# A change to a kernel

A Trainium2 kernel in raw Bass. Each change is traced through the code before it is run; then its result is given, and at the end why.

## The inputs

From the reference program:

~~~python
D_MODEL = 1024
BATCH = 1
SEQ = 256
DEPTH = 2
GRID_W = 64
CTX_LEN = 256
HEAD_DIM = 64
D_CONV = 512
CONV_K = 31
NA_HEADS = 8
NA_MAX_ROWS = 8
NA_COLS = 16
WA_HEADS = 8
WA_KV_HEADS = 2
WA_WINDOW = 128
WA_BLOCK = 128
ROPE_BASE = 10000.0
EPS = 1e-6
D_NA = NA_HEADS * HEAD_DIM
D_WA = WA_HEADS * HEAD_DIM
D_WA_KV = WA_KV_HEADS * HEAD_DIM
SPLIT_SIZES = (2 * D_CONV, D_CONV, D_NA, D_NA, D_NA, D_NA, D_WA, D_WA_KV, D_WA_KV, D_WA, 3 * D_MODEL)
D_IN = sum(SPLIT_SIZES)
SPLIT_POINTS = tuple(int(v) for v in np.cumsum(SPLIT_SIZES)[:-1])
SPLIT_STARTS = (0,) + SPLIT_POINTS
NSA_HEADS = 8
NSA_GROUPS = 2
CMP_BLOCK = 32
CMP_STRIDE = 16
CMP_HIDDEN = 256
SEL_BLOCK = 64
SEL_TOPK = 8
NSA_WINDOW = 512
SWA_HEADS = 8
SWA_GROUPS = 2
SWA_WINDOW = 128
FOX_HEADS = 8
FOX_GATE_BIAS = 3.0
Q_BLOCK = 128
REL_BUCKETS = 32
REL_MAX_DIST = 128
D_FF = 2816
N_BRANCH = 3
LN_EPS = 1e-5
DN_ALPHA = (2 * DEPTH) ** 0.25
DN_BETA = (8 * DEPTH) ** -0.25
W_A = NSA_HEADS * HEAD_DIM
def setup_inputs(seed=0):
    out = dict(first_inputs(seed))
    for name, value in second_inputs(seed + 1).items():
        if name != "x":
            out[name + "_2"] = value
    return out
def setup_inputs(seed=0):
    import zlib
    import numpy as np
    out = dict(_drawn_inputs(seed))
    spreads = {}
    factors = {'ctx': 3.548,
     'norm_g': 8.0,
     'b_ada': 5.718,
     'conv_b': 8.0,
     'cln_g': 8.0,
     'cln_b': 8.0,
     'na_q_norm': 8.0,
     'na_k_norm': 8.0,
     'na_rpb': 8.0,
     'wa_q_norm': 8.0,
     'wa_k_norm': 8.0,
     'wa_sink': 8.0,
     'cmp_pe_k_2': 8.0,
     'cmp_pe_v_2': 7.578,
     'cmp_k_w1_2': 3.358,
     'cmp_k_w2_2': 3.446,
     'swa_sinks_2': 8.0,
     'fox_b_f_2': 64.0,
     'b_gate_2': 64.0}
    for name, (base, spread) in spreads.items():
        noise = np.random.default_rng([zlib.crc32(name.encode()), seed]).standard_normal(out[name].shape)
        drawn = base * np.exp(spread * noise) if base else spread * noise
        out[name] = jnp.asarray(drawn.astype(out[name].dtype))
    for name, factor in factors.items():
        out[name] = (out[name] * factor).astype(out[name].dtype)
    return out
~~~

## The kernel

This version passes the check below. Parts that the changes do not touch are left out, as marked.

~~~python
from contextlib import ExitStack
import numpy as np
import concourse.bass as bass
from concourse import mybir
F32 = mybir.dt.float32
F32R = mybir.dt.float32r
ALU = mybir.AluOpType
ACT = mybir.ActivationFunctionType
AX = mybir.AxisListType
P = 128
D = 1024
KT = D // P
S = 256
DEPTH = 2
DH = 64
# ... lines 16 to 22 left out
CB = 16
HALF = CB * P // 2
RING = 4
NC_CMP = 15
CMP_T = 32
# ... lines 28 to 31 left out
A_VAL, A_GATE_IN, A_GATE, NQ, NK, NV, N_GATE, WQ, WK, WV, W_GATE, MERGE = (
    0, 512, 1024, 1536, 2048, 2560, 3072, 3584, 4096, 4224, 4352, 4864)
QA = 0
KCMP, VCMP, KSLC, VSLC, KWIN, VWIN = (512 + 128 * i for i in range(6))
GA = 1280
QB, KB, VB = 1304, 1816, 1944
# ... lines 38 to 44 stand in the diff
FFN_UP_CHUNKS = FT
FFN_DOWN_CHUNKS = FT // 2
MIX_CHUNKS = 15
CMP_CHUNKS = 4
CHUNKS1 = ADA_CHUNKS + GLU_CHUNKS + QKV_CHUNKS + 3 * (GATE_CHUNKS + MERGE_CHUNKS) + OUT_CHUNKS
# ... lines 50 to 63 left out
RUN = 5 * 31 + GRID_W
# ... lines 65 to 74 left out
        self.sem, self.n = sem, 0
def build(nc, wstream, xT, ctxT, cT, consts, vecs, rpb, rel, out):
    ctx = ExitStack()
    with ctx:
        names = {}
        def sb(name, shape, dt=F32, stack=ctx, side="left"):
            names[name] = names.get(name, 0) + 1
            if names[name] > 1:
                name = f"{name}_{names[name]}"
            return stack.enter_context(nc.sbuf_tensor(name, shape, dt, side=side))
# ... lines 85 to 87 left out
        w_hi = sb("w_hi", [P, 2, CB * P], F32R)
        w_lo = sb("w_lo", [P, 2, CB * P], F32R)
        x = sb("x", [P, KT, 2 * S])
        sb("half_line", [P, HALF_LINE])
        x_hi = sb("x_hi", [P, KT, 2 * S], F32R)
        x_lo = sb("x_lo", [P, KT, 2 * S], F32R)
# ... lines 94 to 98 left out
        def const(name, rows=P):
            a, b = CONSTS[name]
            return cst[0:rows, a:b]
# ... lines 102 to 107 left out
        chunk_done = count("chunk_done")
        acc_free = count("acc_free")
# ... lines 110 to 124 left out
        upper = count("upper")
# ... lines 126 to 131 left out
        cosined = count("cosined")
        finished = count("finished")
        stored = count("stored")
# ... lines 135 to 140 stand in the diff
            c = g0[0] + s + RING
            sp.wait_ge(split_done.sem, 2 * (c - RING + 1) + 4 * i)
            sp.wait_ge(landed[c % 2].sem, 16 * (c // 2 + i))
            sp.dma_start(ring[:, (c + 2 * i) % RING, :], wstream[c + 2 * i]).then_inc(landed[c % 2].sem, 16)
        def round_next(act, i, s):
            c = g0[0] + s + 1
            act.wait_ge(landed[c % 2].sem, 16 * (c // 2 + i + 1))
            if c > 1 or not isinstance(i, int) or i:
                act.wait_ge(chunk_done.sem, c - 1 + 2 * i)
            for half in range(2):
# ... lines 151 to 156 stand in the diff
            for half in range(2):
                rest_half(dve, c, i, half)
# ... lines 159 to 164 stand in the diff
            pairs = n // 2
            if pairs >= 4:
                lead = 0 if g0[0] else 1
# ... lines 168 to 181 left out
        def acc(s, n, at=0):
            a = 2048 * ((g0[0] + s) % 2) + at
            return psum[:, a:a + n]
        def pe_half(pe, i, s, half):
            pe.wait_ge(split_done.sem, 2 * (g0[0] + s) + 1 + half + 4 * i)
        def pe_acc(pe, i, s):
            c = g0[0] + s
            if c > 1 or not isinstance(i, int) or i:
                pe.wait_ge(acc_free.sem, c - 1 + 2 * i)
        def three(pe, o, w_cols, c, hi, lo, first, last):
            pe.matmul(o, w_hi[:, c, w_cols], hi, start=first, stop=False)
            pe.matmul(o, w_hi[:, c, w_cols], lo, start=False, stop=False)
            return pe.matmul(o, w_lo[:, c, w_cols], hi, start=False, stop=last)
        def pe_columns(pe, i, s, hi, lo, tok, kt=KT, before=None):
# ... lines 196 to 206 left out
            mm.then_inc(chunk_done.sem, 1)
        def pe_side_by_side(pe, hi, lo, before, tok=S):
            pe_acc(pe, 0, 0)
            pe_half(pe, 0, 0, 1)
            for k in range(KT):
                before(k)
                for m in range(2):
                    mm = three(pe, acc(0, tok, m * 512), slice((m * KT + k) * P, (m * KT + k + 1) * P), g0[0] % 2,
                               hi(k), lo(k), k == 0, k == KT - 1)
            mm.then_inc(chunk_done.sem, 1)
        def pe_rows(pe, i, s, tok, cols):
            pe_acc(pe, i, s)
            c = (g0[0] + s) % 2
            for t in range(tok // P):
                for k in range(KT):
                    if t == 0 and k % (KT // 2) == 0:
# ... lines 223 to 228 stand in the diff
                    mm = pe.matmul(o, hi, w_lo[:, c, w], start=False, stop=k == KT - 1)
            mm.then_inc(chunk_done.sem, 1)
        def pe_stacked(pe, i, s, o, both, first, last):
            c = (g0[0] + s) % 2
            for k in range(KT):
                if k % (KT // 2) == 0:
                    pe_half(pe, i, s, 2 * k // KT)
# ... lines 236 to 238 left out
            mm.then_inc(chunk_done.sem, 1)
# ... lines 240 to 243 left out
        def start_stage(c_in):
            with nc.Block() as block:
# ... lines 246 to 252 left out
                def _(act):
                    act.dma_start(c_in[:], cT).then_inc(loaded.sem, 16)
                    act.wait_ge(landed[0].sem, 16)
                    for half in range(2):
                        h = slice(half * HALF, (half + 1) * HALF)
                        act.activation(w_hi[:, 0, h], ring[:, 0, h], ACT.Copy).then_inc(hi_done.sem, 1)
# ... lines 259 to 261 left out
                def _(dve):
                    for half in range(2):
                        h = slice(half * HALF, (half + 1) * HALF)
                        dve.wait_ge(hi_done.sem, 1 + half)
                        dve.tensor_tensor(w_lo[:, 0, h], ring[:, 0, h], w_hi[:, 0, h].bitcast(F32),
                                          ALU.subtract).then_inc(split_done.sem, 1)
            step.n, loaded.n = 1, 16
        def mod_stage(mod, rows, layer, scratch, tables):
            b, r0, s0, lb = step.n, rooted.n, scaled_x.n, loaded.n
            b_ada = par(layer, "b_ada")
            with nc.Block() as block:
# ... lines 273 to 287 left out
                def _(act):
                    inverse_root(act, psum[:, 1024:1024 + 2 * S], rs[:], eps_col, r0)
                    if layer == 0:
                        act.wait_ge(read.sem, read.n + 1)
                        act.activation(tables[2][:], psum[0:2 * HEADS, 2048:2048 + 511], ACT.Copy).then_inc(read.sem, 1)
                @block.vector
                def _(dve):
# ... lines 295 to 304 left out
                    dve.tensor_tensor(mod[:], v[:, :, 2:4], mod[:], ALU.add).then_inc(step.sem, 1)
# ... lines 306 to 309 left out
                    dve.wait_ge(rooted.sem, r0 + 2)
                    for k in range(KT):
                        dve.tensor_tensor(scratch(k), x[:, k, :], rs[:], ALU.mult).then_inc(scaled_x.sem, 1)
# ... lines 313 to 396 left out
        def inverse_root(act, mean_square, rs, eps, done):
            act.activation(rs, mean_square, ACT.Ln, bias=eps).then_inc(rooted.sem, 1)
            act.wait_ge(rooted.sem, done + 1)
            act.activation(rs, rs, ACT.Exp, scale=-0.5).then_inc(rooted.sem, 1)
# ... lines 401 to 403 left out
        def model_norm(mod, scales, scratch):
            m0, u0, l0, s0 = mixed.n, upper.n, lower.n, scaled_x.n
# ... lines 406 to 467 left out
        def layer_norm(layer, which):
            gains, biases = par(layer, f"ln{which}_g"), par(layer, f"ln{which}_b")
            r0, s0, u0, l0 = rooted.n, scaled_x.n, upper.n, lower.n
# ... lines 471 to 510 left out
        class Attention:
# ... lines 512 to 585 left out
            def dve(self, dve, t):
# ... lines 587 to 630 left out
                if v in self.ends and self.halves:
                    pair = self.steps[v]["pair"]
                    hi, lo = self.dst(pair)
# ... lines 634 to 653 left out
            def act_exp(self, act, t):
# ... lines 655 to 668 left out
                if self.halves and v in self.ends:
                    pair = self.steps[v]["pair"]
                    hi, _lo = self.dst(pair)
                    act.wait_ge(summed.sem, self.at(summed, v))
                    act.activation(hi, self.out(pair)[:, 0:hi.shape[1]], ACT.Copy).then_inc(taken_hi.sem, 1)
        def attention_buffers(st, keys, turned_at=None, side="left"):
# ... lines 675 to 677 left out
        def merge_stage(layer, branches, y, sg, prod, op_hi, op_lo, tok, take_out, halves):
# ... lines 679 to 685 left out
            u0, l0, m0, a0, w0 = upper.n, lower.n, mixed.n, added.n, gpart.n
# ... lines 687 to 702 left out
            b0, c0, q0, r0, s0, f0 = step.n, centred.n, squared.n, rooted.n, scaled_x.n, affine.n
# ... lines 704 to 866 left out
        eps_col, ln_eps_col = consts_small[:, 0:1], consts_small[:, 1:2]
# ... lines 868 to 878 left out
        def block1(layer):
            tok = 2 * S if layer == 0 else S
            sets = tok // S
            with ExitStack() as st:
                conv_out = sb("conv_out", [P, 4, tok], stack=st)
                nq = sb("nq", [P, 4, tok], stack=st)
                wq = sb("wq", [P, 4, tok], stack=st)
                with ExitStack() as st5:
                    nk = sb("nk", [P, 4, 2 * S], stack=st5, side="right")
                    nv = sb("nv", [P, 4, 512], stack=st5, side="right")
                    def scratch_of_x(k):
                        return (nk, nv)[k // 4][:, k % 4, :]
                    with ExitStack() as st2:
                        rows = sb("rows", [4, 3 * D], stack=st2)
# ... lines 893 to 899 left out
                    wk = sb("wk", [P, 2, 2 * S], stack=st5, side="right")
                    wv = rs[:].rearrange("p (a b) -> p a b", a=4)
# ... lines 902 to 934 left out
        def glu_stage(layer, cpad, glu_gate, tok, norm, na_bias):
# ... lines 936 to 940 left out
            with nc.Block() as block:
# ... lines 942 to 950 left out
                def _(pe):
                    hi, lo = model_operand(tok)
                    for j in range(n):
# ... lines 954 to 957 left out
                        if j < 2:
                            pe.wait_ge(loaded.sem, lb + 32)
                            for h in range(4 * j, 4 * j + 4):
                                if h >= 4:
                                    pe.wait_ge(hpart.sem, p0 + h - 3)
                                rows = bass.AP(na_bias.tensor, na_bias.offset + raw + h * RUN,
# ... lines 964 to 968 left out
                def _(act):
                    norm.act(act)
                    for j in range(n):
                        if j:
                            round_next(act, j // 2, j % 2)
                        act.wait_ge(chunk_done.sem, g0[0] + j + 1)
# ... lines 975 to 1021 left out
        class Conv:
# ... lines 1023 to 1029 left out
            def taps(self, dve, first, end):
                sets = self.tok // S
                for c in range(first, end):
# ... lines 1033 to 1036 left out
                    if k == 0:
                        dve.tensor_scalar(o, src, wc, self.b[:, ct:ct + 1], ALU.mult, ALU.add
                                          ).then_inc(conv_step.sem, 1)
                    else:
                        dve.wait_ge(conv_step.sem, self.c0 + c - 3)
                        dve.scalar_tensor_tensor(out=o, in0=src, scalar=wc, in1=o, op0=ALU.mult, op1=ALU.add
                                                 ).then_inc(conv_step.sem, 1)
        def qkv_stage(layer, tok, conv, nq, nk, nv, wq, wk, wv, tmp, st):
# ... lines 1045 to 1071 stand in the diff
                        t = plan[e][1]
                        pe.wait_ge(acc_free.sem, g0[0] + e + 1)
                        if e >= 2:
# ... lines 1075 to 1093 stand in the diff
                            mean_squares(j - 1)
                        if j - 2 in turns:
                            turn(j - 2)
                @block.scalar
                def _(act):
                    for j, (gain, t, o) in enumerate(plan):
# ... lines 1100 to 1109 stand in the diff
                            if j >= 2:
                                act.wait_ge(normed.sem, n0 + j - 1)
                            act.activation(squares_of(j), a, ACT.Square).then_inc(acc_free.sem, 1)
                        e = j - 1
# ... lines 1114 to 1121 stand in the diff
                    for a in (0, 2):
                        dve.tensor_scalar(gains[:, a:a + 1], vec[:, layer, first + a:first + a + 1], DH ** -0.5,
                                          None, ALU.mult).then_inc(read.sem, 1)
                        dve.tensor_copy(gains[:, a + 1:a + 2], vec[:, layer, first + a + 1:first + a + 2]
                                        ).then_inc(read.sem, 1)
                    for j in range(n):
                        rest_next(dve, j // 2, j % 2)
                        if j - 3 in turns:
                            m = turns.index(j - 3)
# ... lines 1131 to 1138 stand in the diff
                def _(pool):
                    def norm(e):
                        pool.wait_ge(gpart.sem, w0 + e + 1)
                        pool.wait_ge(rooted.sem, r0 + 2 * e + 2)
                        o = plan[e][2]
                        pool.tensor_tensor(o, o, squares_of(e), ALU.mult).then_inc(normed.sem, 1)
# ... lines 1145 to 1171 stand in the diff
            normed.n += normal
# ... lines 1173 to 1178 stand in the diff
        def steps_of(tok, q, k, group, vals, bias, sink, pair0):
            steps = []
            for pair in range(4):
# ... lines 1182 to 1186 left out
                             bias=[bias(a, tile) if tile < 2 else const("zeros") for a in h],
# ... lines 1188 to 1224 left out
        class RelBias:
# ... lines 1226 to 1246 left out
            def dve(self, dve, part):
                dve.wait_ge(parted.sem, self.f0 + part + 1)
                for k in (range(6), range(6, 8))[part]:
                    dve.tensor_tensor(rel_bias[:, 2 * k:2 * k + 2, :], self.bank(k).rearrange("p (h k) -> p h k", h=2),
                                      const("causal" if k < 4 else "causal_band").unsqueeze(1).to_broadcast(
                                          [P, 2, 256]), ALU.add).then_inc(mixed.sem, 1)
# ... lines 1253 to 1260 left out
        def ffn_stage(layer, norm, more=True, bias=None):
# ... lines 1262 to 1266 left out
            d0, v0 = tile_done.n, updated.n
            def tile_ready(n):
                return (updated.sem, v0 + n + 1) if n < KT - 1 else (acc_free.sem, g0[0] + up + down)
            r0, h0, l0, x0 = read.n, upper.n, lower.n, affine.n
            with ExitStack() as st:
# ... lines 1272 to 1286 left out
                with nc.Block() as block:
# ... lines 1288 to 1293 left out
                    def _(pe):
                        hi, lo = (lambda k: x_hi[:, k, at:at + S]), (lambda k: x_lo[:, k, at:at + S])
# ... lines 1296 to 1337 left out
                    def _(act):
                        if norm:
                            norm.act(act)
                        def chunk(i, s):
                            if not (norm and first(i, s)):
                                round_next(act, i, s)
                            act.wait_ge(chunk_done.sem, g0[0] + s + 1 + 2 * i)
                            act.wait_ge(acc_free.sem, g0[0] + s - 1 + 2 * i)
                            act.activation(gate[:, s, :], acc(s, S), ACT.Silu).then_inc(read.sem, 1)
# ... lines 1347 to 1353 left out
                    def _(dve):
                        if norm:
                            norm.dve(dve)
                        def chunk(i, s):
                            if not (norm and first(i, s)):
                                rest_next(dve, i, s)
                            dve.wait_ge(read.sem, r0 + s + 1 + 2 * i)
# ... lines 1361 to 1371 left out
                        for n, m in enumerate(order):
                            if n < KT - 1:
                                dve.wait_ge(tile_done.sem, d0 + n + 1)
                            else:
                                dve.wait_ge(chunk_done.sem, g0[0] + up + down)
# ... lines 1377 to 1384 left out
                    def _(pool):
                        def chunk(i, s):
                            j = 2 * i + s
                            pool.wait_ge(acc_free.sem, g0[0] + s + 1 + 2 * i)
                            pool.tensor_copy(h_hi[:, j, :], hid[:, s, :]).then_inc(upper.sem, 1)
                            pool.wait_ge(upper.sem, h0 + s + 1 + 2 * i)
                            pool.tensor_tensor(h_lo[:, j, :], hid[:, s, :], h_hi[:, j, :].bitcast(F32),
                                               ALU.subtract).then_inc(lower.sem, 1)
# ... lines 1393 to 1399 left out
        def mix_stage(layer):
            with ExitStack() as st:
# ... lines 1402 to 1404 left out
                qb = (x_hi[:, 4:8, S:], x_lo[:, 4:8, S:])
                qa = [sb("qa", [P, 4, S], F32R, stack=st) for _ in range(2)]
                v_b = sb("v_b", [P, 2, 160], stack=st, side="right")
                def queries(qs):
                    return [("kk", tuple(t[:, m:m + 2, :] for t in qs), DH ** -0.5) for m in (0, 2)]
                def in_place_of(qs):
                    return lambda p: tuple(t[:, p, :] for t in qs)
                with ExitStack() as st2:
# ... lines 1413 to 1418 left out
                    with ExitStack() as st3:
                        project_and_compress(layer, [("kv", kv_cmp, 1.0), ("kd", tuple(a[:] for a in kk_sw), 1.0),
                                                     *queries(qa), ("r", v_sw[:], 1.0), ("r", v_b[:], 1.0)],
                                             layer_norm(layer, 1), kkc, vc, v_b, gates, st3)
                    qc = [sb("qc", [P, 4, S], F32R, stack=st, side="right") for _ in range(2)]
                    kkb = [sb("kkb", [P, 2, S], F32R, stack=st, side="right") for _ in range(2)]
                    fox_bias = [sb("fox_bias", [P, HEADS, P * (qt + 1)], stack=st, side="right") for qt in range(2)]
                    forget = Forget(layer, v_b, fox_bias, st)
                    bufs = attention_buffers(st, S, side="right")
# ... lines 1428 to 1434 stand in the diff
                with ExitStack() as st2:
                    y = sb("y", [P, KT, S], stack=st2)
                    sg = sb("sg", [P, 4, S], stack=st2)
                    others = Attention(other_steps(layer, (qb, qc), kkb, kkf, v_b, v_c, fox_bias),
                                       lambda pair: in_place_of((qb, qc)[pair // 4])(pair % 4), bufs,
                                       turn_bank=3072, outs=(2560, 3584), halves=True)
                    attend_and_merge(others, (qa, qb, qc), y, sg, prod, par(layer, "half_b_gate"),
                                     Moments(list(range(KT)), 1024))
        def woven(steps, halves, extra=()):
            out, done = [], 0
# ... lines 1445 to 1451 left out
        def pe_half_columns(pe, j, half, hi, lo, kt, place, middle, before=None):
# ... lines 1453 to 1464 left out
        def pe_half_rows(pe, j, t, cols, middle):
# ... lines 1466 to 1470 left out
            for k in range(KT):
# ... lines 1472 to 1474 left out
                hi, lo = x_hi[:, k, t * P:t * P + P], x_lo[:, k, t * P:t * P + P]
# ... lines 1476 to 1510 left out
        def round_ahead(act, j, half):
            c = g0[0] + j + 1
            if half == 0:
                act.wait_ge(landed[c % 2].sem, 16 * (c // 2 + 1))
                act.wait_ge(chunk_done.sem, c - 1)
# ... lines 1516 to 1530 stand in the diff
                    split = SplitSteps(pe, a)
                    for what, j, half in items:
                        if what == "step":
# ... lines 1534 to 1546 stand in the diff
                    def take(j):
                        kind, o, scale = plan[j]
                        act.wait_ge(chunk_done.sem, g0[0] + j + 1)
# ... lines 1550 to 1555 stand in the diff
                        if j and half == 0:
                            take(j - 1)
                        round_ahead(act, j, half)
# ... lines 1559 to 1561 left out
                def _(dve):
                    def take(j):
                        kind, o, scale = plan[j]
                        if kind == "kk":
# ... lines 1566 to 1571 stand in the diff
                        elif what == "extra":
                            forget.dve(dve, j)
                        else:
                            rest_behind(dve, j, half)
                            if j and half == 1:
                                take(j - 1)
# ... lines 1578 to 1583 stand in the diff
            for b in range(3):
                for h in range(2):
                    seq += [("merge", b, 2 * h), ("merge", b, 2 * h + 1), ("proj", b, h)]
# ... lines 1587 to 1589 left out
            u0, l0, a0, p0 = upper.n, lower.n, added.n, parted.n
# ... lines 1591 to 1600 left out
            with nc.Block() as block:
# ... lines 1602 to 1605 left out
                def _(pe):
                    hi, lo = model_operand(S)
                    split = SplitSteps(pe, a)
                    for what, j, half in items:
# ... lines 1610 to 1621 left out
                        elif kind == "out":
                            def y_made(k):
                                if k in (0, 4, 6) and i == 0:
                                    pe.wait_ge(lower.sem, l0 + (0, 4, 6).index(k) + 1)
# ... lines 1626 to 1629 left out
                        if half:
                            mm.then_inc(chunk_done.sem, 1)
# ... lines 1632 to 1635 left out
                def _(act):
                    def y_upper(m):
                        act.activation(x_hi[:, m, 0:S], y[:, m, :], ACT.Copy, scale=0.5).then_inc(upper.sem, 1)
                    def take(j):
                        kind, b, i = seq[j]
                        if kind == "merge":
                            act.wait_ge(chunk_done.sem, g0[0] + j + 1)
# ... lines 1643 to 1653 left out
                    def half_chunk(j, half):
# ... lines 1655 to 1657 left out
                        if (j, half) == (last_proj, 1):
                            act.wait_ge(chunk_done.sem, g0[0] + j)
# ... lines 1660 to 1664 left out
                def _(dve):
                    def y_lower(part, m):
                        dve.wait_ge(upper.sem, u0 + part + 1)
# ... lines 1668 to 1670 left out
                    def take(j):
                        kind, b, i = seq[j]
                        if kind == "out":
                            xs = x[:, 2 * i:2 * i + 2, 0:S]
                            dve.wait_ge(chunk_done.sem, g0[0] + j + 1)
                            dve.scalar_tensor_tensor(out=xs, in0=xs, scalar=DN_ALPHA,
                                                     in1=acc(j, 2 * S).rearrange("p (m t) -> p m t", m=2),
                                                     op0=ALU.mult, op1=ALU.add).then_inc(acc_free.sem, 1)
# ... lines 1679 to 1728 left out
        def project_and_compress(layer, plan, norm, kkc, vc, v_b, gates, st):
            flat = sb("flat", [P, 4, CMP_T // 2, NC_CMP], stack=st)
            sb("half_line", [P, HALF_LINE], stack=st)
            both = sb("both", [P, 2, CMP_T // 2, P], F32R, stack=st)
            rows = sb("rows", [DH, 2, 256], stack=st)
# ... lines 1734 to 1737 left out
            low, high = slice(0, DH), slice(DH, P)
            u0, rb, hb, lb, b, gb = upper.n, read.n, hpart.n, lpart.n, step.n, gpart.n
            c0, d0, s0 = copied.n, doubled.n, stored.n
            halves = [j for j, (kind, _, _) in enumerate(plan) if kind in ("kd", "kk")]
# ... lines 1742 to 1898 left out
        class Forget:
# ... lines 1900 to 1911 left out
            def dve(self, dve, part):
# ... lines 1913 to 1931 left out
                if part > 4 and part % 2:
                    for h in range(part - 5, part - 3):
                        dve.wait_ge(read.sem, self.rb + part - 3)
                        for qt in range(2):
                            nk = P * (qt + 1)
# ... lines 1937 to 1948 left out
            def pe(self, pe, part):
# ... lines 1950 to 1959 left out
                if part >= 4 and part % 2 == 0:
                    if part == 4:
                        pe.wait_ge(step.sem, self.b + 9)
                    else:
                        pe.wait_ge(mixed.sem, self.m0 + 2 * (part - 4))
# ... lines 1965 to 2018 left out
        with nc.Block() as block:
            @block.vector
            def _(dve):
                dve.wait_ge(rooted.sem, rooted.n)
                for k in range(KT):
                    dve.scalar_tensor_tensor(out=x[:, k, 0:S], in0=x[:, k, 0:S], scalar=gains[:, k:k + 1],
                                             in1=rs[:, 0:S], op0=ALU.mult, op1=ALU.mult).then_inc(scaled_x.sem, 1)
# ... lines 2026 to 2037 left out
def _cols(w, cols):
    kt = w.shape[0] // P
    return w[:, cols].reshape(kt, P, -1, P).transpose(1, 2, 0, 3).reshape(P, -1)
def _rows(w, cols):
    a = np.zeros((w.shape[0], 256), w.dtype)
    a[:, :len(cols)] = w[:, cols]
# ... lines 2044 to 2051 stand in the diff
    n = 0
    def put(a):
        nonlocal n
        out[n] = a
        n += 1
    def span(w, a, m):
        for c in range(a, a + m, 256):
            put(_cols(w, _r(c, 256)))
    def merge(w_gate, at, w_proj):
        for h in range(2):
            span(w_gate, at + 512 * h, 512)
            put(_cols(w_proj, _r(512 * h, 512)))
    for l in range(DEPTH):
        w = v["w_in"][l]
        for c in range(0, 3 * D, 256):
# ... lines 2067 to 2078 stand in the diff
        span(v["w_o"][l], 0, D)
    for l in range(DEPTH):
        def ffn(name):
            w1, w2 = v[name + "_w1_2"][l], v[name + "_w2_2"][l]
            for t in range(FT):
                put(_cols(w1, np.concatenate([_r(t * P, P), _r(D_FF + t * P, P)])))
# ... lines 2085 to 2088 left out
        for pair in ((KCMP, VCMP), (KSLC, KWIN)):
            put(_cols(w, np.concatenate([_r(c, 128) for c in pair])))
        span(w, QA, 512)
        put(_rows(w, np.concatenate([_r(VSLC, 128), _r(VWIN, 128)])))
        put(_rows(w, np.concatenate([_r(VB, 128), _r(GA, 24), _r(FC, 8)])))
        for name in ("cmp_k_w1_2", "cmp_v_w1_2"):
# ... lines 2095 to 2101 stand in the diff
            put(_rows(w, _r(VC + c, 256)))
        for b, proj in enumerate(("w_br_a_2", "w_br_b_2", "w_br_c_2")):
            merge(v["w_gate_2"][l], D * b, v[proj][l])
        span(v["w_out_2"][l], 0, D)
# ... lines 2106 to 2110 left out
    def put(l, name, a):
        s, e = VECS[name]
        out[:, l, s:e] = a
# ... lines 2114 to 2136 left out
def constants():
    out = np.zeros((P, N_CONST), np.float32)
    def put(name, a):
        s, e = CONSTS[name]
        out[:a.shape[0], s:e] = a
# ... lines 2142 to 2161 left out
    put("band", np.concatenate([np.where(abs(128 * q + p[:, None] - k[None]) <= 128, 0.0, -BIG) for q in range(2)],
                               axis=1))
# ... lines 2164 to 2167 left out
    put("cmp_mask", np.concatenate([np.where(ends[None] <= 128 * q + p[:, None], 0.0, -BIG) for q in range(2)],
                                   axis=1))
# ... lines 2170 to 2181 left out
def kernel(**inputs):
# ... lines 2183 to 2185 left out
    def tiles(a):
# ... lines 2187 to 2203 left out
~~~

## The check

Each version is built for the chip and then run in the instruction-level simulator with its race detector on. The run must end, and the outputs must be finite and agree with the reference within bounds. A version can fail by a data race, a semaphore race, a deadlock, NaN or inf, wrong values, a read of memory that it has not written, or a refusal by the build. The simulator fills memory that was never written with NaN and refuses most reads of bytes that still belong to an earlier tile.

## Change 1, to the kernel above

~~~diff
--- before.py
+++ after.py
@@ -38,7 +38,7 @@
 QC, KC, VC, FC = 2072, 2584, 3096, 3608
 ADA_CHUNKS = 12
 GLU_CHUNKS = 4
-QKV_CHUNKS = 10
+QKV_CHUNKS = 9
 GATE_CHUNKS = 2
 MERGE_CHUNKS = 6
 OUT_CHUNKS = 4
@@ -135,6 +135,7 @@
         copied = count("copied")
         doubled = count("doubled")
         g0 = [0]
+        half_empty = set()
         def load_ahead(sp, n):
             each_chunk(sp, min(n, CHUNKS + 1 - RING - g0[0]), lambda i, s: load_one(sp, i, s))
         def load_one(sp, i, s):
@@ -151,6 +152,8 @@
                 round_half(act, c, i, half)
         def round_half(act, c, i, half):
             h = slice(half * HALF, (half + 1) * HALF)
+            if isinstance(i, int) and half and c + 2 * i in half_empty:
+                h = slice(HALF, HALF + 8)
             act.activation(w_hi[:, c % 2, h], ring[:, (c + 2 * i) % RING, h], ACT.Copy).then_inc(hi_done.sem, 1)
         def rest_next(dve, i, s):
             c = g0[0] + s + 1
@@ -159,6 +162,8 @@
         def rest_half(dve, c, i, half):
             h = slice(half * HALF, (half + 1) * HALF)
             dve.wait_ge(hi_done.sem, 2 * c + 1 + half + 4 * i)
+            if isinstance(i, int) and half and c + 2 * i in half_empty:
+                h = slice(HALF, HALF + 8)
             dve.tensor_tensor(w_lo[:, c % 2, h], ring[:, (c + 2 * i) % RING, h],
                               w_hi[:, c % 2, h].bitcast(F32), ALU.subtract).then_inc(split_done.sem, 1)
         def each_chunk(eng, n, body):
@@ -223,6 +228,22 @@
                         pe_half(pe, i, s, 2 * k // KT)
                     o = acc(s, cols, t * 256)
                     w = slice(k * 256, k * 256 + cols)
+                    hi, lo = x_hi[:, k, t * P:t * P + P], x_lo[:, k, t * P:t * P + P]
+                    pe.matmul(o, hi, w_hi[:, c, w], start=k == 0, stop=False)
+                    pe.matmul(o, lo, w_hi[:, c, w], start=False, stop=False)
+                    mm = pe.matmul(o, hi, w_lo[:, c, w], start=False, stop=k == KT - 1)
+            mm.then_inc(chunk_done.sem, 1)
+        def pe_keys_and_values(pe, i, s):
+            pe_acc(pe, i, s)
+            c = (g0[0] + s) % 2
+            pe_half(pe, i, s, 0)
+            for k in range(KT):
+                three(pe, acc(s, 2 * S), slice(k * P, k * P + P), c, x_hi[:, k, :], x_lo[:, k, :], k == 0, k == KT - 1)
+            pe_half(pe, i, s, 1)
+            for t in range(2 * S // P):
+                o = acc(s, P, 512 + t * P)
+                for k in range(KT):
+                    w = slice(HALF + k * P, HALF + k * P + P)
                     hi, lo = x_hi[:, k, t * P:t * P + P], x_lo[:, k, t * P:t * P + P]
                     pe.matmul(o, hi, w_hi[:, c, w], start=k == 0, stop=False)
                     pe.matmul(o, lo, w_hi[:, c, w], start=False, stop=False)
@@ -1045,27 +1066,38 @@
             sets = tok // S
             gains = sb("gains", [P, 4], stack=st)
             sines = sb("sines", [P, 2, S], stack=st)
-            plan = [(1, 2 * S, nk[:, 0:2, :]), (1, 2 * S, nk[:, 2:4, :]), (3, 2 * S, wk[:, :, :]),
+            wk_once = sb("wk_once", [P, 1, 2 * S], stack=st)
+            plan = [(1, 2 * S, nk[:, 0:2, :]), (1, 2 * S, nk[:, 2:4, :]), (3, 2 * S, wk_once[:]),
+                    (2, tok, wq[:, 0:2, 0:tok]), (2, tok, wq[:, 2:4, 0:tok]),
                     (0, tok, nq[:, 0:2, 0:tok]), (0, tok, nq[:, 2:4, 0:tok]),
-                    (2, tok, wq[:, 0:2, 0:tok]), (2, tok, wq[:, 2:4, 0:tok]),
-                    (None, 2 * S, nv[:, :, 0:256]), (None, 2 * S, nv[:, :, 256:512]), (None, 2 * S, wv)]
+                    (None, 2 * S, nv[:, :, 0:256]), (None, 2 * S, nv[:, :, 256:512])]
+            tiles = [o.shape[1] for _, _, o in plan]
+            KEYS = 2
             n = QKV_CHUNKS
             normal = 7
-            turns = (2, 5, 6)
+            turns = (2, 3, 4)
             here = CONV_K * 4 - Conv.LATER
             share = [0] + [t // S for _, t, _ in plan]
             cuts = [round(here * sum(share[:j + 1]) / sum(share)) for j in range(n + 1)]
             b, r0, w0, n0, t0, s0, f0, c0, d0 = (c.n for c in (
                 step, rooted, gpart, normed, rotated, sined, cosined, finished, read))
+            b0 = doubled.n
             def spare(e, k):
                 a = 2048 * ((g0[0] + e) % 2) + 1024
                 return psum[:, a:a + k]
             def squares_of(e):
-                return tmp[:, 2 * (e % 2):2 * (e % 2) + 2, 0:plan[e][1]]
+                return tmp[:, 2 * (e % 2):2 * (e % 2) + tiles[e], 0:plan[e][1]]
             with nc.Block() as block:
                 @block.sync
                 def _(sp):
-                    load_ahead(sp, n)
+                    for j in range(n):
+                        load_one(sp, j // 2, j % 2)
+                        if j == 6:
+                            sp.wait_ge(finished.sem, c0 + 1)
+                            for g, once in enumerate((slice(0, DH), slice(DH, P))):
+                                for both in (slice(0, DH), slice(DH, P)):
+                                    sp.dma_start(wk[both, g, :], wk_once[once, 0, :]).then_inc(doubled.sem, 16)
+                    sp.wait_ge(doubled.sem, b0 + 64)
                 @block.tensor
                 def _(pe):
                     def mean_squares(e):
@@ -1075,19 +1107,21 @@
                             pe.wait_ge(rooted.sem, r0 + 2 * (e - 2) + 1)
                             if e - 2 in turns:
                                 pe.wait_ge(sined.sem, s0 + turns.index(e - 2) + 1)
-                        for m in range(2):
+                        for m in range(tiles[e]):
                             mm = pe.matmul(spare(e, 1024)[:, m * t:m * t + t], const("head_mean"),
                                            squares_of(e)[:, m, :], start=True, stop=True)
                         mm.then_inc(step.sem, 1)
                     def turn(e):
                         pe.wait_ge(normed.sem, n0 + e + 1)
-                        for m in range(2):
+                        for m in range(tiles[e]):
                             mm = pe.matmul(spare(e, 512)[:, m * S:m * S + S], const("rotate"),
                                            plan[e][2][:, m, 0:S], start=True, stop=True)
                         mm.then_inc(rotated.sem, 1)
                     for j, (gain, t, o) in enumerate(plan):
                         if gain is None:
-                            pe_rows(pe, j // 2, j % 2, t, min(256, o.shape[2]))
+                            pe_rows(pe, j // 2, j % 2, t, 256)
+                        elif j == KEYS:
+                            pe_keys_and_values(pe, j // 2, j % 2)
                         else:
                             pe_columns(pe, j // 2, j % 2, *model_operand(t), t)
                         if 0 <= j - 1 < normal:
@@ -1100,10 +1134,12 @@
                         round_next(act, j // 2, j % 2)
                         act.wait_ge(chunk_done.sem, g0[0] + j + 1)
                         if gain is None:
-                            a = acc(j % 2, 1024).rearrange("p (t c) -> p t c", t=4)[:, :, 0:o.shape[2]]
+                            a = acc(j % 2, 1024).rearrange("p (t c) -> p t c", t=4)
                             act.activation(o, a, ACT.Copy).then_inc(acc_free.sem, 1)
                         else:
-                            a = acc(j % 2, 2 * t).rearrange("p (m t) -> p m t", m=2)
+                            a = acc(j % 2, tiles[j] * t).rearrange("p (m t) -> p m t", m=tiles[j])
+                            if j == KEYS:
+                                act.activation(wv, acc(j % 2, 512, 512).rearrange("p (t c) -> p t c", t=4), ACT.Copy)
                             act.wait_ge(read.sem, d0 + 4)
                             act.activation(o, a, ACT.Identity, scale=gains[:, gain:gain + 1]
                                            ).then_inc(gpart.sem, 1)
@@ -1114,8 +1150,8 @@
                         if 0 <= e < normal:
                             act.wait_ge(step.sem, b + e + 1)
                             t = plan[e][1]
-                            inverse_root(act, spare(e, 2 * t).rearrange("p (m t) -> p m t", m=2), squares_of(e),
-                                         eps_col, r0 + 2 * e)
+                            inverse_root(act, spare(e, tiles[e] * t).rearrange("p (m t) -> p m t", m=tiles[e]),
+                                         squares_of(e), eps_col, r0 + 2 * e)
                 @block.vector
                 def _(dve):
                     first = VECS["na_q"][0]
@@ -1131,8 +1167,9 @@
                             dve.wait_ge(rotated.sem, t0 + m + 1)
                             if m:
                                 dve.wait_ge(finished.sem, c0 + m)
-                            dve.tensor_tensor(sines[:], spare(j - 3, 2 * S).rearrange("p (m t) -> p m t", m=2),
-                                              const("sin").unsqueeze(1).to_broadcast([P, 2, S]), ALU.mult
+                            k = tiles[j - 3]
+                            dve.tensor_tensor(sines[:, 0:k], spare(j - 3, k * S).rearrange("p (m t) -> p m t", m=k),
+                                              const("sin").unsqueeze(1).to_broadcast([P, k, S]), ALU.mult
                                               ).then_inc(sined.sem, 1)
                         conv.taps(dve, cuts[j], cuts[j + 1])
                 @block.gpsimd
@@ -1145,27 +1182,27 @@
                     def cosine(e):
                         pool.wait_ge(rotated.sem, t0 + turns.index(e) + 1)
                         q = plan[e][2][:, :, 0:S]
-                        pool.tensor_tensor(q, q, const("cos").unsqueeze(1).to_broadcast([P, 2, S]), ALU.mult
+                        pool.tensor_tensor(q, q, const("cos").unsqueeze(1).to_broadcast([P, tiles[e], S]), ALU.mult
                                            ).then_inc(cosined.sem, 1)
                     def finish(e):
                         m = turns.index(e) + 1
                         pool.wait_ge(cosined.sem, f0 + m)
                         pool.wait_ge(sined.sem, s0 + m)
                         q = plan[e][2][:, :, 0:S]
-                        pool.tensor_tensor(q, q, sines[:], ALU.add).then_inc(finished.sem, 1)
+                        pool.tensor_tensor(q, q, sines[:, 0:tiles[e]], ALU.add).then_inc(finished.sem, 1)
                     norm(0)
                     norm(1)
                     norm(2)
                     cosine(2)
                     norm(3)
                     finish(2)
+                    cosine(3)
                     norm(4)
+                    finish(3)
+                    cosine(4)
                     norm(5)
-                    cosine(5)
+                    finish(4)
                     norm(6)
-                    finish(5)
-                    cosine(6)
-                    finish(6)
             step.n += normal
             rooted.n += 2 * normal
             gpart.n += normal
@@ -1173,6 +1210,7 @@
             for c in (rotated, sined, cosined, finished):
                 c.n += len(turns)
             read.n += 4
+            doubled.n += 64
             used(n)
         def before_zeros(t, at, zeros):
             return bass.AP(t.tensor, t.offset + at, [list(t.ap[0]), [zeros - at, 2], [1, 256]])
@@ -1428,7 +1466,7 @@
                     near = Attention(nsa_steps(qa, kkc, kks, kkw, v_sw, vc, gates), in_place_of(qa), bufs,
                                      turn_bank=3072, outs=(512, 2560), halves=True)
                     attend_and_project(near, forget, [
-                        *queries(qb), ("kk", (kkb[0][:], kkb[1][:]), 1.0), *queries(qc),
+                        *queries(qb), ("kd", (kkb[0][:], kkb[1][:]), 1.0), *queries(qc),
                         ("kk", (kkf[0][:, 0:2, :], kkf[1][:, 0:2, :]), 1.0),
                         ("kk", (kkf[0][:, 2:4, :], kkf[1][:, 2:4, :]), 1.0),
                         ("r", v_c[:, 0:4:2, :], 1.0), ("r", v_c[:, 1:4:2, :], 1.0)])
@@ -1516,15 +1554,28 @@
             round_half(act, c, 0, half)
         def attend_and_project(a, forget, plan):
             n = len(plan)
-            u0 = upper.n
-            halves = [j for j, (kind, _, _) in enumerate(plan) if kind == "kk"]
+            u0, c0, d0 = upper.n, copied.n, doubled.n
+            halves = [j for j, (kind, _, _) in enumerate(plan) if kind in ("kk", "kd")]
+            KEYS = 2
+            half_empty.add(g0[0] + KEYS)
+            low, high = slice(0, DH), slice(DH, P)
             items = woven(a.length, 2 * n, [(e, 2 * e + 1) for e in range(forget.PARTS)])
             def result(j):
                 return acc(j, 512).rearrange("p (m t) -> p m t", m=2)
             with nc.Block() as block:
                 @block.sync
                 def _(sp):
-                    load_ahead(sp, n)
+                    for j in range(n):
+                        load_one(sp, j // 2, j % 2)
+                        if j == KEYS + 2:
+                            sp.wait_ge(upper.sem, u0 + halves.index(KEYS) + 1)
+                            sp.wait_ge(copied.sem, c0 + 2)
+                            sp.wait_ge(acc_free.sem, g0[0] + KEYS + 1)
+                            for part in plan[KEYS][1]:
+                                t = part.bitcast(F32)
+                                sp.dma_start(t[high, 0, :], t[low, 0, :]).then_inc(doubled.sem, 16)
+                                sp.dma_start(t[low, 1, :], t[high, 1, :]).then_inc(doubled.sem, 16)
+                    sp.wait_ge(doubled.sem, d0 + 64)
                 @block.tensor
                 def _(pe):
                     hi, lo = model_operand(S)
@@ -1534,13 +1585,13 @@
                             split.step(j)
                         elif what == "extra":
                             forget.pe(pe, j)
-                        else:
+                        elif (j, half) != (KEYS, 1):
                             kind, o, _ = plan[j]
                             if kind == "r":
                                 mm = pe_half_rows(pe, j, half, o.shape[2], split.rest)
                             else:
                                 mm = pe_half_columns(pe, j, half, hi, lo, KT, lambda m: acc(j, S, S * m), split.rest)
-                            if half:
+                            if half or j == KEYS:
                                 mm.then_inc(chunk_done.sem, 1)
                 @block.scalar
                 def _(act):
@@ -1550,6 +1601,9 @@
                         act.wait_ge(acc_free.sem, g0[0] + j)
                         if kind == "r":
                             act.activation(o, result(j)[:, :, 0:o.shape[2]], ACT.Copy).then_inc(acc_free.sem, 1)
+                        elif kind == "kd":
+                            for g, (r, done) in enumerate(((low, copied), (high, upper))):
+                                act.activation(o[0][r, g, :], acc(j, S)[r], ACT.Copy).then_inc(done.sem, 1)
                         else:
                             act.activation(o[0], result(j), ACT.Copy, scale=scale).then_inc(upper.sem, 1)
                     def half_chunk(j, half):
@@ -1566,6 +1620,12 @@
                             dve.wait_ge(upper.sem, u0 + halves.index(j) + 1)
                             dve.scalar_tensor_tensor(out=o[1], in0=result(j), scalar=scale, in1=o[0].bitcast(F32),
                                                      op0=ALU.mult, op1=ALU.subtract).then_inc(acc_free.sem, 1)
+                        elif kind == "kd":
+                            dve.wait_ge(upper.sem, u0 + halves.index(j) + 1)
+                            dve.wait_ge(copied.sem, c0 + 1)
+                            for g, (r, done) in enumerate(((low, copied), (high, acc_free))):
+                                dve.tensor_tensor(o[1][r, g, :], acc(j, S)[r], o[0][r, g, :].bitcast(F32),
+                                                  ALU.subtract).then_inc(done.sem, 1)
                     for what, j, half in items:
                         if what == "step":
                             a.dve(dve, j)
@@ -1578,6 +1638,8 @@
                     rest_behind(dve, n, 0)
                     take(n - 1)
             upper.n += len(halves)
+            copied.n += 2
+            doubled.n += 64
             used(n)
         def attend_and_merge(a, branches, y, sg, prod, bias, moments):
             seq = []
@@ -2044,8 +2106,10 @@
     return a.reshape(-1, P, 256).transpose(1, 0, 2).reshape(P, -1)
 def _r(a, n):
     return np.arange(a, a + n)
-def _twice(a):
-    return np.concatenate([_r(a, DH), _r(a, DH), _r(a + DH, DH), _r(a + DH, DH)])
+def _cols_and_rows(w, cols, rows):
+    a = np.zeros((w.shape[0], 128), w.dtype)
+    a[:, :len(rows)] = w[:, rows]
+    return np.concatenate([_cols(w, cols), a.reshape(-1, P, 128).transpose(1, 0, 2).reshape(P, -1)], axis=1)
 def weight_stream(v):
     out = np.empty((CHUNKS + 1, P, CB * P), np.float32)
     out[CHUNKS] = 0.0
@@ -2067,12 +2131,11 @@
             put(_rows(v["w_ada"][l], _r(c, 256)))
         span(w, A_VAL, 1024)
         span(w, NK, 512)
-        put(_cols(w, _twice(WK)))
+        put(_cols_and_rows(w, _r(WK, 128), _r(WV, 128)))
+        span(w, WQ, 512)
         span(w, NQ, 512)
-        span(w, WQ, 512)
         for c in (0, 256):
             put(_rows(w, _r(NV + c, 256)))
-        put(_rows(w, _r(WV, 128)))
         for b, (gate, proj) in zip((1, 2, 0), ((N_GATE, "w_proj_b"), (W_GATE, "w_proj_c"), (A_GATE, "w_proj_a"))):
             span(w, gate, 512)
             merge(w, MERGE + D * b, v[proj][l])
@@ -2095,7 +2158,7 @@
             for t in range(2):
                 put(_rows(v[name][l][t * D:(t + 1) * D], _r(0, 256)))
         span(w, QB, 512)
-        put(_cols(w, _twice(KB)))
+        put(_cols_and_rows(w, _r(KB, 128), _r(0, 0)))
         span(w, QC, 512)
         span(w, KC, 512)
         for c in (0, 256):
~~~

### Trace

1. Hunks in order.
   - `QKV_CHUNKS` goes from 10 to 9.
   - `half_empty` is a new Python set. `round_half` and `rest_half` shrink the second half to 8 columns for chunks in it.
   - `pe_rows` keeps its body; `pe_keys_and_values` is added, using PSUM columns 0..511 and 512..1023 of the accumulator.
   - `qkv_stage`: new `wk_once`, reordered plan, `tiles`, `KEYS`, turns (2,3,4), SP copies into `wk` on `doubled`, PE/ACT/DVE/Pool shapes by `tiles`, a new `wv` activation, reordered Pool queue.
   - `mix_stage`: `kkb` becomes kind "kd". `attend_and_project` gets SP copies, a skipped PE half, split ACT and DVE takes on `copied`, `upper`, `acc_free`.
   - Host: `_twice` becomes `_cols_and_rows`; stream order follows.

2. Stream order against the plan. Host puts: NK two chunks, WK with WV, WQ two, NQ two, NV two: 9. The plan reads nk, nk, keys, wq, wq, nq, nq, nv, nv. They match. `_cols` of 128 columns gives [P, 1, 8, 128] flattened, 1024 columns; the rows part gives 8*128 = 1024. The sum is 2048 = CB*P. For KB the rows part is zeros: `a[:, :0] = w[:, []]` is legal. MIX_CHUNKS stays 15, with one KB chunk as before. Is `_twice` used elsewhere? The KSLC/KWIN pair is built with concatenations of 128, so that printed use does not need it. Lines 2044 onward are in the diff and the other uses are replaced.

3. `pe_keys_and_values`. HALF = 1024. Keys use w columns k*128 in 0..1023, moving x_hi[:, k, :] of 512: one bank. Values: out columns 512 + t*128, t = 0..3, ends at 1024: the second bank. Each t runs k = 0..7 with `start=k == 0` before the next t, so a later start clears only bits of finished groups. The Trainium skill's PSUM page says first_mm clears bits, not data, over the bank, so finished values stay. PE waits half 0 then half 1. One `chunk_done` at the end; matmuls complete in order. Legal.

4. PSUM of chunk 2: half (g0+2)%2, columns 0..1023; `spare` is 1024..2047 of the same half. `mean_squares(2)` writes 512 columns, `turn(2)` writes 256. Disjoint banks from the accumulator.

5. ACT for j = 2: `wv` activation without an increment, then the wait on `read`, then `act.activation(o, a, Identity)` incrementing `gpart`, then the square incrementing `acc_free`. Does the missing increment matter? `acc_free` comes from the later Square on the same engine. The PSUM page calls ScalarE's queue strict FIFO, so its activations finish in order as far as completion of the third implies the first. PE's next write to the accumulator columns of that half, chunk 4, waits `acc_free >= c-1`, i.e. chunk 2's. The `wv` reader comes in a later block. `wv` is a view of `rs`: `wv = rs[:].rearrange("p (a b) -> p a b", a=4)`, 512 columns, shape [128,4,128]; the activation input is [128,4,128]. Is `rs` still read at that moment? The normalisation ended in the glu stage, and formerly the write occurred at chunk 9 of the same block. Within this stage `inverse_root` uses `squares_of(e)`, not `rs`. No overlap seen.

6. `squares_of(e)` for e = 2: tmp[:, 0:1, 0:512]. `act.wait_ge(normed, n0+j-1)` for j = 2 needs normed 1, norm(0). Square(2) writes the slot of e = 0. Fine. `plan[2][2]` is [128,1,512]; a is [128,1,512].

7. Pool order, with turns (2,3,4). The sines buffer is single: DVE writes sines for m at j-3 = 2,3,4, i.e. j = 5,6,7, each waiting `rotated >= t0+m+1` and `finished >= c0+m`. Does Pool make progress? norm(0..2), cosine(2) waits rotated 1. PE: turn(j-2) at iteration j = 4, after pe_columns(4) and mean_squares(3). mean_squares(3) waits rooted 2*1+1 (e-2 = 1) and acc_free 4, and e-2 in turns? 1 no. Then turn(2) waits normed n0+3, from norm(2), which Pool reaches without rotated. Good. cosine(2) runs; norm(3) needs gpart 4 and rooted 8. rooted 8 comes from ACT's inverse_root for e = 3, at ACT iteration j = 4. finish(2) needs sined 1, by DVE at j = 5: rest_next(j=5) first, then rotated 1.

8. Iteration j = 5 on PE: pe_columns(5), mean_squares(4): waits sined 1 and normed or rooted of e = 2. turn(3) needs normed 4: norm(3) precedes finish(2) in Pool. Good. DVE sined 1 at its j = 5 depends on rest_next(5), i.e. the rounding of chunk 6, which needs ACT round_next(5): chunk_done through chunk 4. ACT j = 5: round, wait chunk_done 6, wait normed n0+4 (norm 3): before finish(2). Good. ACT's e = 4: step 5, from mean_squares(4), which waits sined 1. DVE j = 5 does not wait on that. Then j = 6: ACT round_next(6), normed n0+5 = norm(4), which in Pool follows finish(2) and cosine(3). cosine(3) needs rotated 2 = turn(3) at PE j = 5. turn(3) follows mean_squares(4) and needs norm(3). Good. finish(2) needs sined 1. norm(4) needs rooted 10, ACT at j = 5. Resolves.

9. PE j = 6: mean_squares(5) waits acc_free 6, sined 2 (turns.index(3)+1). DVE sined 2 at j = 6 waits rest_next(6), rotated 2, finished 1. ACT round_next(6) comes before its square. turn(4) needs norm(4). Good. norm(4), finish(3) needs sined 2. cosine(4) needs rotated 3 at PE j = 6. ACT j = 7: gain None, no normed wait; ACT j = 6's e = 5 needs step 6, after sined 2. norm(5) after cosine(4). DVE j = 7: rotated 3, finished 2, then sined 3. PE j = 7: mean_squares(6) waits sined 3, which needs rest_next(7), needing ACT round_next(7), chunk_done through 6: already met. ACT e = 6 at j = 7 waits step 7. Does norm(6) sit after finish(4)? Nobody waits on it before block end. No cycle.

10. Does turn(4) overwrite something unread? spare(4) is 2048*((g0+4)%2)+1024; mean_squares(4)'s result was read by rooted, implied by norm(4). mean_squares(6) waits sined 3. Good. Is `sines[:, 0:1]` then 2 wide guarded by finished? Yes.

11. SP: `load_one` for j = 0..6 then waits finished 1. Chunk loads after that: j = 7, 8, i.e. ring chunks g0+11, g0+12; needed only in later stages. finish(2) depends on chunk 6's split at most (DVE j = 5), already loaded. Good. Copies wk[both, g, 0..511] from wk_once[once, 0]: heads 0 and 1 each duplicated across 64-partition halves, four DMAs, 64. Is tokens beyond S rotated? No: turned slice 0:S, as before; norm(2) covers all 512 and finish follows it. SP's finished wait covers finish(2) only, but norm(2) preceded, with cosine waiting on rotated after normed 3. Good. `load_one` uses s and i: c+2i = g0+j+4. The old `min(n, CHUNKS+1-RING-g0)` cap does not bind at qkv; likewise chunks after attend_and_project (merge 22, FFN) are many.

12. wk_once space: 2 KiB per partition more on the left, in `st`. The total cannot be formed from printed lines. It is the `st` passed in by the caller; wq, nq sizes are unchanged.

13. attend_and_project. KEYS = 2: queries(qb) gives two entries, then kd at 2. half_empty gets g0+2. Rounding of chunk 2 is `round_ahead(act, 1, half)`: c = g0+2, i = 0, half 1 shortened. Chunk in-ring is right. PE skips (2,1), so `pe_half_columns(pe, 2, 0, ...)` does m = 0: all of `acc(2,S,0)`, and increments chunk_done. But does the skipped half hold a needed wait? PE's next, (3,0), waits its own split count, which is greater.

14. Does skipping drop `split.rest` work? `middle` is called per half; its lines are left out, as are SplitSteps'. The name and `split.step(j)` suggest a step's PE work is cut, with the remainder issued inside the next half chunk. If a step preceded (2,1), its rest would come at the next step or half. Could `woven` put step, (2,1), step? SplitSteps may flush at step entry; not shown. The Attention length against 30 halves decides the interleaving, and the same class must cope with a step followed by a step or by an extra, since items are woven by counts.

15. Extras: (e, 2e+1), unaffected. ACT take(2) in round (3,0): waits chunk_done g0+3, acc_free g0+2; writes o[0][low,0,:] → copied, o[0][high,1,:] → upper. chunk_done at (2,0) versus w buffer reuse: ACT rounding of chunk 4 overwrites w[0] after chunk_done 3: correct.

16. DVE take(2): upper and copied c0+1, then low → copied c0+2, high → acc_free. `copied` has ACT then DVE increments; DVE's first waits for c0+1, so ordered. PSUM read once per instruction, quadrants aligned: starts 0 and 64; ACT in low rows and DVE ordered by both waits. acc_free increments after the low subtract on the same in-order engine.

17. SP waits upper, copied c0+2, acc_free g0+3: all four writes finished. After j = 4, chunk g0+8 loaded. take(2) occurs at DVE (3,1), needing chunk 4 at most. Copies: t[high,0] from t[low,0], t[low,1] from t[high,1]: group 0 on both halves, group 1 too. upper is counted by `halves` including "kd". Does anyone else increment upper, copied or acc_free here? Attention uses summed, taken_hi; Forget uses read, step, mixed in printed lines. DMA with a bitcast both sides is F32 to F32, no cast. A float32r later read sees rounded bits.

18. The stationary slices of w_hi second half not refreshed hold old data but no PE read occurs. The race detector finds no reader.

19. Forecast: a pass. The riskiest new access is SP's copy into `kkb` beside the two-engine writes, closed by `sp.wait_ge(copied.sem, c0 + 2)` with the `acc_free` wait. What remains is the hidden `split.rest` handling and the unsummed space of `wk_once`.

Verdict before the run: it passes the check (chance of passing: 77 in 100).

### Result

The version passed the check. It also gave the right result on a Trainium2 chip.

## Why change 1 passed

A near version deadlocked:

~~~text
DeadlockException: Deadlock detected!
simulate(): machine quiescent with 6 timeline(s) still parked — deadlock:
  Core 0: PL waits for DVE, DVE waits for PL.
  The program has branches, so an instruction said to be still to come may never run.
  Core 0: PL is stuck at I-2086 (TensorTensor, kernel.py:1192): sined (Sem127) is 2 and must be >= 3. DVE I-7231 (TensorTensor, kernel.py:1171) would add 1, but comes 612 instructions after I-2097, where DVE is stuck; 1 more instruction would add to it.
[cut]
~~~

From that version to this one:

~~~diff
--- before.py
+++ after.py
@@ -1069,6 +1069,6 @@
             wk_once = sb("wk_once", [P, 1, 2 * S], stack=st)
             plan = [(1, 2 * S, nk[:, 0:2, :]), (1, 2 * S, nk[:, 2:4, :]), (3, 2 * S, wk_once[:]),
+                    (2, tok, wq[:, 0:2, 0:tok]), (2, tok, wq[:, 2:4, 0:tok]),
                     (0, tok, nq[:, 0:2, 0:tok]), (0, tok, nq[:, 2:4, 0:tok]),
-                    (2, tok, wq[:, 0:2, 0:tok]), (2, tok, wq[:, 2:4, 0:tok]),
                     (None, 2 * S, nv[:, :, 0:256]), (None, 2 * S, nv[:, :, 256:512])]
             tiles = [o.shape[1] for _, _, o in plan]
@@ -1076,5 +1076,5 @@
             n = QKV_CHUNKS
             normal = 7
-            turns = (2, 5, 6)
+            turns = (2, 3, 4)
             here = CONV_K * 4 - Conv.LATER
             share = [0] + [t // S for _, t, _ in plan]
@@ -1093,5 +1093,5 @@
                     for j in range(n):
                         load_one(sp, j // 2, j % 2)
-                        if j == 5:
+                        if j == 6:
                             sp.wait_ge(finished.sem, c0 + 1)
                             for g, once in enumerate((slice(0, DH), slice(DH, P))):
@@ -1197,11 +1197,11 @@
                     norm(3)
                     finish(2)
+                    cosine(3)
                     norm(4)
+                    finish(3)
+                    cosine(4)
                     norm(5)
-                    cosine(5)
+                    finish(4)
                     norm(6)
-                    finish(5)
-                    cosine(6)
-                    finish(6)
             step.n += normal
             rooted.n += 2 * normal
@@ -2133,6 +2133,6 @@
         span(w, NK, 512)
         put(_cols_and_rows(w, _r(WK, 128), _r(WV, 128)))
+        span(w, WQ, 512)
         span(w, NQ, 512)
-        span(w, WQ, 512)
         for c in (0, 256):
             put(_rows(w, _r(NV + c, 256)))
~~~

The easiest place to break is the count of DVE trips after `QKV_CHUNKS` falls from 10 to 9. DVE makes the sines of entry e only at trip e + 3: `if j - 3 in turns` inside `for j in range(n)`, so the last trip is j = 8 and the largest entry that can be turned is 5. Here `turns = (2, 3, 4)` gives trips 5, 6 and 7, and all three `sined` increments occur.

The near version kept `turns = (2, 5, 6)`, which needs trips 5, 8 and 9. Trip 9 does not exist with n = 9, so `sined` stops at 2 while Pool's `finish(6)` waits for `s0 + 3`. The message says so: "sined (Sem127) is 2 and must be >= 3". The DVE instruction that would add one is 612 instructions after the point where DVE waits for Pool, which is likely the later layer's use of the same line. The kernel before the change had n = 10, so trip 9 existed and served entry 6. Moving wq ahead of nq in the plan lets the turned entries come early. The rule comes from the code, and the message confirms it.

The trace in hindsight. The forecast was right. Steps 7 to 9 decided it: they place the three sines at "j = 5,6,7" and follow `sined` to 3 without a cycle. They do not set those trips against the last trip, j = 8, which is the margin that the near version lacked.

Step 14 is false in "30 halves": the plan of `attend_and_project` has 9 entries, so `woven` gets 2n = 18; 30 is twice `MIX_CHUNKS`.

Step 14 also guessed at `SplitSteps` and `woven`, step 12 lacked a space total, and step 5 assumed the left-out readers of `rs`. The pass settles the build's space and these orders for the simulated run.

To carry over. When a chunk loop is shortened and work for entry e is issued a fixed number of trips later inside it, check that the last entry plus that lag is still below the new trip count, and that each semaphore wait on that work can reach its value.
